# A change to a kernel

A Trainium2 kernel in raw Bass. Each change is traced through the code before it is run; then its result is given, and at the end why.

## The inputs

From the reference program:

~~~python
D_MODEL = 1024
BATCH = 1
SEQ = 256
DEPTH = 1
N_META = 16
NORM_EPS = 1e-5
GLA_HEADS = 4
GLA_KEY = D_MODEL // 2
GLA_VAL = D_MODEL
GLA_DK = GLA_KEY // GLA_HEADS
GLA_DV = GLA_VAL // GLA_HEADS
GLA_GATE_RANK = 16
GLA_GATE_NORM = 16.0
GLA_CHUNK = 64
RWKV_HEAD = 64
RWKV_WIDTH = D_MODEL
RWKV_HEADS = RWKV_WIDTH // RWKV_HEAD
RWKV_DECAY_RANK = 64
RWKV_A_RANK = 64
RWKV_GATE_RANK = 160
RWKV_GN_EPS = 64e-5
N_EXPERTS = 32
TOP_K = 4
D_EXPERT = D_MODEL
SWIGLU_LIMIT = 7.0
SWIGLU_ALPHA = 1.702
IN_SPLITS = (GLA_KEY, GLA_KEY, GLA_VAL, GLA_VAL, GLA_GATE_RANK,
             RWKV_WIDTH, RWKV_WIDTH, RWKV_WIDTH, RWKV_DECAY_RANK, RWKV_A_RANK, RWKV_GATE_RANK,
             D_MODEL, D_MODEL)
D_IN = sum(IN_SPLITS)
kernel_name = 'hybrid_gla_rwkv7_moe_block'
~~~

The reference program's inputs, by name, type and shape:

~~~text
x: float32 [1, 256, 1024]
meta_tokens: float32 [16, 1024]
norm_mix_g: float32 [1, 1024]
w_in: float32 [1, 1024, 8496]
w_gla_a2: float32 [1, 16, 512]
b_gla_a: float32 [1, 512]
gla_norm_g: float32 [1, 256]
w_gla_o: float32 [1, 1024, 1024]
mu_r: float32 [1, 1024]
mu_k: float32 [1, 1024]
mu_v: float32 [1, 1024]
mu_w: float32 [1, 64]
mu_a: float32 [1, 64]
mu_g: float32 [1, 160]
w_decay2: float32 [1, 64, 1024]
b_decay: float32 [1, 1024]
w_a2: float32 [1, 64, 1024]
b_a: float32 [1, 1024]
w_gate2: float32 [1, 160, 1024]
k_k: float32 [1, 1024]
k_a: float32 [1, 1024]
r_k: float32 [1, 16, 64]
ln_x_g: float32 [1, 1024]
ln_x_b: float32 [1, 1024]
w_rwkv_o: float32 [1, 1024, 1024]
w_out: float32 [1, 1024, 1024]
norm_ffn_g: float32 [1, 1024]
w_router: float32 [1, 1024, 32]
b_router: float32 [1, 32]
w_exp_gu: float32 [1, 32, 1024, 2048]
b_exp_gu: float32 [1, 32, 2048]
w_exp_down: float32 [1, 32, 1024, 1024]
b_exp_down: float32 [1, 32, 1024]
norm_final_g: float32 [1024]
~~~

## The kernel

This version passes the check below. Parts that the changes do not touch are left out, as marked.

~~~python
import concourse.bass as bass
from concourse import mybir
from contextlib import ExitStack
import numpy as np
P = 128
D = 1024
SEQ = 256
N_META = 16
T = SEQ + N_META
KC = D // P
CHUNK = 64
PAD = -N_META % CHUNK
NCHUNK = (T + PAD) // CHUNK
TP = NCHUNK * CHUNK
GH, GDK, GDV = 4, 128, 256
HEAD = 64
NORM_EPS = 1e-5
RWKV_GN_EPS = 64e-5
GATE_NORM = 16.0
DECAY_SCALE = float(np.exp(-0.5))
NE = 32
TOPK = 4
FE = 1024
LIMIT = 7.0
ALPHA = 1.702
SLOTS = 64
BLOCKS = SEQ // SLOTS
ITEMS = NE + SEQ * TOPK // SLOTS + 1
PIECE = 4096
RING = 6
TILE = 32
LEVELS = 5
PARAMS = {}
# ... lines 34 to 37 left out
    PARAMS[_name] = _at
    _at += _n
NPARAM = _at
MU = PARAMS["mu_r"]
CONSTS = {}
# ... lines 43 to 47 left out
NCONST = _at
MOE_CONSTS = {}
# ... lines 50 to 53 left out
NMOE_CONST = _at
def constants():
# ... lines 56 to 66 left out
    slots = np.tile(np.arange(SLOTS)[None, :], (P, 2))
# ... lines 68 to 71 left out
def block_kernel(nc, A):
    f32, i32, u32 = mybir.dt.float32, mybir.dt.int32, mybir.dt.uint32
    ALU, ACT, AX = mybir.AluOpType, mybir.ActivationFunctionType, mybir.AxisListType
    ds = bass.ds
    with ExitStack() as ctx:
        ctx.enter_context(nc.allow_non_contiguous_dma("rows of a piece"))
        FLOATS = 53000
        arena = ctx.enter_context(nc.sbuf_tensor("arena", [P, FLOATS], f32))
        ps = ctx.enter_context(nc.psum_tensor("ps", [P, 8 * 512], f32))
        sems = {}
        def sem(name):
            if name not in sems:
                sems[name] = ctx.enter_context(nc.semaphore(name))
            return sems[name]
        def at(off, *shape):
            n = int(np.prod(shape))
            assert off + n <= FLOATS
            v = arena[:, off:off + n]
            if len(shape) == 2:
                v = v.rearrange("p (a b) -> p a b", a=shape[0])
            elif len(shape) == 3:
                v = v.rearrange("p (a b c) -> p a b c", a=shape[0], b=shape[1])
            return v
        def bank(b, *shape):
            n = int(np.prod(shape))
            v = ps[:, 512 * b:512 * b + n]
            if len(shape) == 2:
                v = v.rearrange("p (a b) -> p a b", a=shape[0])
            elif len(shape) == 3:
                v = v.rearrange("p (a b c) -> p a b c", a=shape[0], b=shape[1])
            return v
        used = [0]
        def take(n):
            used[0] += n
            return used[0] - n
        ring = [take(PIECE) for _ in range(RING)]
        o_h, o_u = take(KC * T), take(KC * T)
# ... lines 109 to 112 left out
        o_gv, o_ra, o_rk, o_rr, o_rv = (take(KC * TP) for _ in range(5))
        o_const, o_par, o_om = take(NCONST), take(NPARAM), take(NPARAM - MU)
        o_coefg, o_coefr, o_sg = take(GH * NCHUNK), take(KC * NCHUNK), take(2 * T)
        eps = at(take(4), 4)
        o_x = take(FLOATS - used[0])
        hT, uT = at(o_h, KC, T), at(o_u, KC, T)
        gq, gk, gv = at(o_late, GH, TP), at(o_gk, GH, TP), at(o_gv, KC, TP)
        ra, rb, rk, rr, rv = (at(o, KC, TP) for o in (o_ra, o_rb, o_rk, o_rr, o_rv))
        late_rows = at(o_late, 4 * SEQ // CHUNK, TP)
        def late(n):
            if isinstance(n, int) and n == NCHUNK:
                return at(o_late + 4 * SEQ // CHUNK * TP, 4 * SEQ // CHUNK, CHUNK)
            return late_rows[:, :, ds(CHUNK * n, CHUNK)]
        def in_rows(x):
            return x.rearrange("p u (b t) -> p u b t", t=CHUNK)
        def by_unit(n):
            return late(n).rearrange("p (u b) t -> p u b t", u=4)
        par = at(o_par, NPARAM)
        om = at(o_om, NPARAM - MU)
        def pcol(name, m=0, n=P):
            return par[0:n, PARAMS[name] + m:PARAMS[name] + m + 1]
        def omcol(name, m=0, n=P):
            c = PARAMS[name] - MU + m
            return om[0:n, c:c + 1]
        def const(name, n):
            return at(o_const + CONSTS[name], n)
        ident, ones, half_ones = const("ident", P), const("ones", P), const("half_ones", P)
# ... lines 140 to 146 left out
        def piece(j, n, w):
            return at(ring[j], n, w)
# ... lines 149 to 151 left out
        GA = slice(32, 48)
# ... lines 153 to 171 left out
        r_sig = at(o_h, 2 * 4 * SEQ // CHUNK, CHUNK)
        g_std = at(o_x + 2 * D, GH, SEQ)
        rv_sq, rs1 = at(o_rv, KC, T), at(o_rk, T)
        h2T, u2T, rs2 = hT[:, :, N_META:], at(o_u, KC, SEQ), at(o_x + 2 * D, SEQ)
        mused = [o_gv]
        def mtake(n):
            mused[0] += n
            assert mused[0] <= o_gv + 5 * KC * TP
            return mused[0] - n
        o_mc = mtake(NMOE_CONST)
        w_r = at(mtake(KC * NE), KC, NE)
        b_r = at(mtake(NE), NE)
        b_dn = at(mtake(D), D)
        assert mused[0] <= o_ra
        mused[0] = o_ra
        u2 = at(mtake(2 * D), 2, D)
        acc = at(mtake(2 * D), 2, D)
        b_gu = at(mtake(2 * FE), 2 * FE)
        g_fin = at(mtake(D), D)
        before = at(o_mc + MOE_CONSTS["before"], P)
        slot_ids = at(o_mc + MOE_CONSTS["slot_ids"], BLOCKS * 2 * SLOTS)
        row_id = at(o_mc + MOE_CONSTS["row_id"], 1)
        ids = at(o_mc + MOE_CONSTS["ids"], P)
        logits, chosen, comb, pos = (at(mtake(2 * NE), 2, NE) for _ in range(4))
        top = at(mtake(16), 2, 8)
        top_i = at(mtake(16), 2, 8)
        top_f = at(mtake(16), 2, 8)
        probs, negmax, psums = at(mtake(8), 2, 4), at(mtake(2), 2), at(mtake(2), 2)
        one_hot, weighted = (at(mtake(2 * TOPK * NE), 2, TOPK, NE) for _ in range(2))
        count, extra, ends, cmp_e, cmp_x = (at(mtake(NE), NE) for _ in range(5))
# ... lines 202 to 213 left out
        def ltake(n):
            lused[0] += n
            assert lused[0] <= o_late + 3 * KC * SEQ
            return lused[0] - n
# ... lines 218 to 225 left out
        class Own:
            def __init__(self, eng, name):
                self.eng, self.sem, self.base, self.n = eng, sem(name), 0, 0
            def done(self, ins):
                ins.then_inc(self.sem, 1)
                self.n += 1
            def wait(self):
                self.eng.wait_ge(self.sem, self.base + self.n)
            def link(self, ins):
                self.done(ins)
                self.wait()
            def enter(self, i, per):
                self.start, self.n, self.per = self.n, 0, per
                self.base = self.start + i * per
            def leave(self, trips):
                assert self.n == self.per, (self.n, self.per)
                self.base, self.n = 0, self.start + trips * self.per
        PRODUCTS = {"h_sumsq": 1, "small_projected": 2, "lora_projected": 8, "gate_projected": 4, "g_sumsq": 1, "y_sum": 1, "y_sumsq": 1, "bonus_sum": 1, "out_gate": 1, "h2_sumsq": 1, "logits": 1, "u2_turned": 2, "h2_turned": 2, "counted": 1, "items_spread": 1, "comb_turned": 1, "dn_bias": 1}
        def product(name, n=1):
            names = list(PRODUCTS)
            return sum(PRODUCTS[x] for x in names[:names.index(name)]) + n
        def credit(eng, *names):
            for name in names:
                eng.sem_inc(sem(name), 1)
        def after(eng, name, n):
            eng.wait_ge(sem(name), n + 1)
        def apart(eng, name):
            eng.sem_inc(sem(name), 1)
        block = ctx.enter_context(nc.Block())
        A_ = A
        @block.sync
        def _(sp):
            sp.dma_start(hT[:, :, :], A_["hT"]).then_inc(sem("h_loaded"), 16)
            sp.dma_start(at(o_const, NCONST), A_["consts"]).then_inc(sem("params_loaded"), 16)
            sp.dma_start(par, A_["params"]).then_inc(sem("params_loaded"), 16)
            sp.dma_start(piece(0, KC, 304), A_["w_small"]).then_inc(sem("slot0"), 16)
            sp.dma_start(w_wa2, A_["w_wa2"]).then_inc(sem("lora_loaded"), 16)
# ... lines 263 to 287 left out
            FREE = {0: 8, 1: 5, 2: 5, 3: 7, 4: 0, 5: 0}
            def first_load(j):
                if FREE[j]:
                    sp.wait_ge(sem(f"slot{j}_free"), FREE[j])
                if j < 4:
                    src = A_["w_gu"][0, 256 * j:256 * j + 256, :].rearrange("(k p) n -> p k n", p=P)
                    sp.dma_start(piece(j, 2, 2048), src).then_inc(sem(f"slot{j}"), 16)
                else:
                    src = A_["w_dn"][0, 512 * (j - 4):512 * (j - 4) + 512, :].rearrange("(k p) n -> p k n", p=P)
                    sp.dma_start(piece(j, 4, 1024), src).then_inc(sem(f"slot{j}"), 16)
# ... lines 298 to 323 left out
        def _(pe):
            mm, tr = nc.tensor.matmul, nc.tensor.transpose
            credit(pe, "act_turned")
            def project(dst, lhs, rhs):
                for k in range(KC):
                    last = mm(dst, lhs(k), rhs(k), start=(k == 0), stop=(k == KC - 1))
                return last
            pe.wait_ge(sem("params_loaded"), 32)
            pe.wait_ge(sem("h_squared"), 1)
            project(bank(0, T), lambda k: ones, lambda k: rv_sq[:, k, :]).then_inc(sem("product"), 1)
# ... lines 334 to 338 left out
            last.then_inc(sem("product"), 1)
            project(bank(2, T), lambda k: small[:, k, 128:256], lambda k: uT[:, k, :]).then_inc(sem("product"), 1)
# ... lines 341 to 349 left out
                   ).then_inc(sem("product"), 1)
# ... lines 351 to 354 left out
                   ).then_inc(sem("product"), 1)
# ... lines 356 to 399 left out
            def fill(u):
                late_half(NCHUNK, 2, 2, 2 * u)
                late_half(NCHUNK, 2, 2, 2 * u + 1)
            def chunk_products(n, sn, c, sc, piece_at=None):
                prep, turn = n is not None, c is not None
                def since(name, k):
                    if not (isinstance(k, int) and k == 0):
                        pe.wait_ge(sem(name), k)
                def turned(b, src):
                    for m, h in pairs:
                        last = mm(bank(b, KC, CHUNK)[h, m, :], src[h, m, :], half_ident[h, :], start=True, stop=True)
                    last.then_inc(sem("turned"), 1)
                def level(l, second):
                    if second:
                        pe.wait_ge(sem("prod_ready"), LEVELS * n + l)
                    else:
                        pe.wait_ge(sem("inv_ready"), LEVELS * n + l)
                    apart(pe, "pe_passed")
                    for m, q in tiles:
                        if second:
                            last = mm(bank(5, KC, TILE)[q, m, :], prod[q, m, :], tileT[q, m, :], start=True, stop=True)
                        else:
                            last = mm(bank(4, KC, TILE)[q, m, :], low_at[q, l - 1, m, :], tile[q, m, :], start=True, stop=True)
                    last.then_inc(sem("step_product" if second else "level_product"), 1)
# ... lines 424 to 441 left out
                    last.then_inc(sem("product"), 1)
# ... lines 443 to 561 left out
            def by_head(src, name):
                for m in range(KC):
                    last = mm(bank(4, KC, SEQ)[:, m, :], half_ones, src[:, m, :], start=True, stop=True)
                last.then_inc(sem("product"), 1)
            def out_unit(odd, u, b0, src):
                w = piece(3 * odd, KC, 512)
                return project(bank(b0, 4, SEQ)[:, u, :], lambda k: w[:, k, P * u:P * u + P], lambda k: src[:, k, real])
# ... lines 569 to 592 left out
            last.then_inc(sem("product"), 1)
            out_unit(1, 2, 0, gv)
            out_unit(1, 3, 0, gv).then_inc(sem("slot3_free"), 1)
            def sum_h2(half):
                pe.wait_ge(sem("h2_squared"), half + 1)
                for k in range(4 * half, 4 * half + 4):
                    last = mm(bank(4, SEQ), ones, rv[:, k, real], start=(k == 0), stop=(k == KC - 1))
                return last
            for n, (src, ready) in ((1, (ra, "r_branch")), (2, (rr, "mixed"))):
                pe.wait_ge(sem(ready), 1)
                for odd, j, first in ((0, 0, 6), (1, 3, 5)):
                    pe.wait_ge(sem(f"slot{j}"), 16 * (first + n))
                    for u in range(4):
                        last = out_unit(odd, u, (0, 4, 0)[n] + 2 * odd, src)
                        if (n, odd, u) == (2, 1, 1):
                            sum_h2(0)
                    last.then_inc(sem(f"slot{j}_free"), 1)
            sum_h2(1).then_inc(sem("product"), 1)
            pe.wait_ge(sem("u2_ready"), KC)
            pe.wait_ge(sem("router_loaded"), 48)
            for blk in range(2):
                for k in range(KC):
                    mm(bank(1, 2, NE)[:, blk, :], u2T[:, k, P * blk:P * blk + P], w_r[:, k, :],
                       start=(k == 0), stop=False)
                last = mm(bank(1, 2, NE)[:, blk, :], ones[0:1, :], b_r[0:1, :], start=False, stop=True)
            last.then_inc(sem("product"), 1)
            for blk in range(2):
                for k in range(KC):
                    last = tr(bank(4 + 2 * blk, KC, P)[:, k, :], u2T[:, k, P * blk:P * blk + P], ident)
                last.then_inc(sem("product"), 1)
            pe.wait_ge(sem("mixed"), 1)
            for blk in range(2):
                if blk:
                    pe.wait_ge(sem("u2_kept"), 1)
                for k in range(KC):
                    last = tr(bank(2 + 2 * blk, KC, P)[:, k, :], h2T[:, k, P * blk:P * blk + P], ident)
                last.then_inc(sem("product"), 1)
            pe.wait_ge(sem("chosen_ready"), 1)
            mm(bank(0, 3, NE)[:, 0, :], before, chosen[:, 0, :], start=True, stop=True)
            mm(bank(0, 3, NE)[:, 1, :], ones, chosen[:, 0, :], start=True, stop=False)
            mm(bank(0, 3, NE)[:, 1, :], before, chosen[:, 1, :], start=False, stop=True)
            mm(bank(0, 3, NE)[:, 2, :], ones, chosen[:, 0, :], start=True, stop=False)
            mm(bank(0, 3, NE)[:, 2, :], ones, chosen[:, 1, :], start=False, stop=True).then_inc(sem("product"), 1)
            def gather(n):
                pe.wait_ge(sem("gather_ready"), n)
                for blk in range(2):
                    for half in range(2):
                        last = mm(bank(2, 512)[64 * half:64 * half + 64, :], gat[:, blk, :],
                                  u2[:, blk, 512 * half:512 * half + 512], start=(blk == 0), stop=(blk == 1))
                last.then_inc(sem("gathered"), 1)
            def turn_x(n):
                pe.wait_ge(sem("xg_ready"), n)
                for q in range(4):
                    last = tr(bank(3, 4, P)[:, q, :], xg[:, P * q:P * q + P], ident)
                last.then_inc(sem("x_turned"), 1)
            def scatter():
                for blk in range(2):
                    for half in range(2):
                        h = slice(64 * half, 64 * half + 64)
                        last = mm(bank(4 + 2 * blk + half, 512), scatT[h, blk, :], ye[h, :], start=True, stop=True)
                last.then_inc(sem("scattered"), 1)
            pe.wait_ge(sem("h2_kept"), 1)
            gather(1)
            turn_x(1)
            pe.wait_ge(sem("extra_items"), 1)
            mm(bank(0, 2, P)[:, 0, :], bc_e, ident, start=True, stop=True)
            mm(bank(0, 2, P)[:, 1, :], bc_b, ident, start=True, stop=True).then_inc(sem("product"), 1)
            pe.wait_ge(sem("comb_ready"), 1)
            for blk in range(2):
                last = tr(bank(1, 2, P)[0:NE, blk, :], comb[:, blk, :], ident)
            last.then_inc(sem("product"), 1)
            pe.wait_ge(sem("combT_ready"), 1)
            pe.wait_ge(sem("h2_kept"), 2)
            pe.wait_ge(sem("u2_kept"), 2)
            pe.wait_ge(sem("moe_loaded"), 48)
            for blk in range(2):
                for half in range(2):
                    last = mm(bank(4 + 2 * blk + half, 512), combT[0:NE, blk, :], b_dn[0:NE, 512 * half:512 * half + 512],
                              start=True, stop=True)
            last.then_inc(sem("product"), 1)
# ... lines 673 to 725 left out
        def _(act):
# ... lines 727 to 733 left out
            act.wait_ge(sem("product"), product("h_sumsq", 1))
# ... lines 735 to 739 left out
                    act.wait_ge(sem("product"), product("small_projected", n + 1))
# ... lines 741 to 752 left out
                act.wait_ge(sem("product"), product("lora_projected", m + 1))
# ... lines 754 to 757 left out
                act.wait_ge(sem("product"), product("gate_projected", h + 1))
# ... lines 759 to 803 left out
            def chunk_copies(n, sn, c, sc, piece_at=None):
                prep, turn = n is not None, c is not None
                def copy(dst, src, needed, k, ready):
                    act.wait_ge(sem(needed), k)
                    apart(act, "act_passed")
                    f(dst, src, ACT.Copy).then_inc(sem(ready), 1)
                def keep_late(n, b):
                    f(late(n)[:, 8 * b:8 * b + 8, :], bank(b, 8, CHUNK), ACT.Copy).then_inc(sem("late_evacuated"), 1)
# ... lines 812 to 825 left out
                if not prep:
                    act.wait_ge(sem("product"), product("g_sumsq", 1))
                    f(g_std, bank(2, GH, SEQ), ACT.Sqrt, scale=1.0 / GDV, bias=eps[:, 0:1]).then_inc(sem("g_std"), 1)
                    act.wait_ge(sem("late_projected"), NCHUNK + 1)
                    keep_late(NCHUNK, 0)
# ... lines 831 to 865 left out
            act.wait_ge(sem("slot2_free"), 5)
            f(late(NCHUNK)[:, 8:16, :], bank(1, 8, CHUNK), ACT.Copy).then_inc(sem("late_evacuated"), 1)
            act.wait_ge(sem("state_ready"), NCHUNK)
            act.dma_start(w_gate2[:, 0, :], A_["w_gate2"][0:128, :]).then_inc(sem("gate2_loaded"), 16)
            act.dma_start(w_gate2[0:32, 1, :], A_["w_gate2"][128:160, :]).then_inc(sem("gate2_loaded"), 16)
            act.wait_ge(sem("y_centred"), 1)
            f(sq, ra[:, :, real], ACT.Square).then_inc(sem("y_squared"), 1)
            act.wait_ge(sem("late_evacuated"), 13)
            f(late(2), late(2), ACT.Sigmoid)
            f(late(3), late(3), ACT.Sigmoid).then_inc(sem("gates_ready"), 1)
            act.wait_ge(sem("product"), product("y_sumsq", 1))
            f(rk[:, :, real], bank(4, KC, SEQ), ACT.Sqrt, scale=1.0 / HEAD, bias=eps[:, 1:2]).then_inc(sem("y_std"), 1)
            act.dma_start(hT[:, :, :], A_["hT"]).then_inc(sem("h_loaded"), 16)
            f(late(4), late(4), ACT.Sigmoid)
            f(late(5), late(5), ACT.Sigmoid).then_inc(sem("gates_ready"), 1)
# ... lines 881 to 883 left out
            ins.then_inc(sem("y_affine"), 1)
            act.wait_ge(sem("slot3_free"), 5)
            act.dma_start(w_r[:, :, :], A_["w_router"]).then_inc(sem("router_loaded"), 16)
            act.dma_start(b_r[0:1, :], A_["b_router"]).then_inc(sem("router_loaded"), 16)
            act.dma_start(at(o_mc, NMOE_CONST), A_["moe_consts"]).then_inc(sem("router_loaded"), 16)
            act.dma_start(b_dn[0:NE, :], A_["b_dn"]).then_inc(sem("moe_loaded"), 16)
            for half in range(2):
                us = slice(4 * half, 4 * half + 4)
                act.wait_ge(sem("h2_ready"), half + 1)
                f(rv[:, us, real], h2T[:, us, :], ACT.Square).then_inc(sem("h2_squared"), 1)
            act.wait_ge(sem("product"), product("h2_sumsq", 1))
            f(rs2, bank(4, SEQ), ACT.Sqrt, scale=1.0 / D, bias=eps[:, 0:1]).then_inc(sem("h2_std"), 1)
            act.wait_ge(sem("product"), product("h2_sumsq", 1))
            act.wait_ge(sem("b_gu_cleared"), 1)
            act.dma_start(b_gu[0:NE, :], A_["b_gu"]).then_inc(sem("moe_loaded"), 16)
            act.dma_start(g_fin[:, :], A_["norm_final_g"].broadcast_to((P, D))).then_inc(sem("moe_loaded"), 16)
            act.wait_ge(sem("top_ready"), 1)
            for blk in range(2):
                own.link(f(negmax[:, blk:blk + 1], top[:, blk, 0:1], ACT.Copy, scale=-1.0))
                ins = f(probs[:, blk, :], top[:, blk, 0:TOPK], ACT.Exp, bias=negmax[:, blk:blk + 1],
                        accum_out=psums[:, blk:blk + 1])
                ins.then_inc(sem("probs_ready"), 1)
            for blk in range(2):
                act.wait_ge(sem("product"), product("u2_turned", blk + 1))
                f(u2[:, blk, :], bank(4 + 2 * blk, D), ACT.Copy).then_inc(sem("u2_kept"), 1)
            for blk in range(2):
                act.wait_ge(sem("product"), product("h2_turned", blk + 1))
                f(acc[:, blk, :], bank(2 + 2 * blk, D), ACT.Copy).then_inc(sem("h2_kept"), 1)
            def keep_x(n):
                act.wait_ge(sem("gathered"), n)
                f(xg, bank(2, 512), ACT.Copy).then_inc(sem("xg_ready"), 1)
                act.wait_ge(sem("x_turned"), n)
                f(xT.rearrange("p a b c -> p (a b c)"), bank(3, 512), ACT.Copy).then_inc(sem("x_ready"), 1)
            keep_x(1)
            act.wait_ge(sem("product"), product("comb_turned", 1))
            f(combT[0:NE, :, :], bank(1, 2, P)[0:NE, :, :], ACT.Copy).then_inc(sem("combT_ready"), 1)
            act.wait_ge(sem("items_ready"), 1)
            n_items = act.value_load(nitems.bitcast(i32)[0:1, 0:1], min_val=NE, max_val=ITEMS)
            with act.Fori(0, n_items) as w:
                act.wait_ge(sem("gate_clamped"), w + 1)
                f(h_sig, h_gate, ACT.Sigmoid, scale=ALPHA).then_inc(sem("gate_sigmoid"), 1)
                keep_x(w + 2)
                act.wait_ge(sem("scat_turned"), w + 1)
                f(scatT.rearrange("p a b -> p (a b)"), bank(4, 2 * P), ACT.Copy).then_inc(sem("scatT_ready"), 1)
                after(act, "act_turned", w + 1)
                f(actT.rearrange("p a b c -> p (a b c)"), bank(2, 512), ACT.Copy).then_inc(sem("actT_ready"), 1)
                act.wait_ge(sem("slot5_free"), w + 1)
                f(ye, bank(3, 512), ACT.Copy).then_inc(sem("ye_ready"), 1)
            after(act, "acc_added", n_items + 1)
            for blk in range(2):
                own.done(f(fin[:, blk, :], acc[:, blk, :], ACT.Square, accum_out=fss[:, blk:blk + 1]))
            own.wait()
            f(frs, fss, ACT.Sqrt, scale=1.0 / D, bias=eps[:, 0:1]).then_inc(sem("final_std"), 1)
        @block.vector
        def _(dve):
# ... lines 939 to 943 left out
            done(v.memset(eps[:, 1:2], RWKV_GN_EPS))
            own.wait()
            v.memset(eps[:, 2:3], 1.0).then_inc(sem("dve_eps"), 1)
            dve.wait_ge(sem("params_loaded"), 32)
            v.tensor_scalar(om, par[:, MU:], -1.0, 1.0, ALU.mult, ALU.add).then_inc(sem("one_minus"), 1)
            dve.wait_ge(sem("h_std"), 1)
            link(v.reciprocal(rs1, rs1))
# ... lines 951 to 966 left out
            dve.wait_ge(sem("gate_min_read"), GH)
            own.wait()
            link(v.tensor_tensor(gq[:, :, PAD:], g_min, g_abs, ALU.subtract))
            for h in range(GH):
                done(v.tensor_tensor_scan(gk[:, h, :], scan_mask, gq[:, h, :], 0.0, ALU.mult, ALU.add))
            own.wait()
            def chunks_of(x, n):
                return x.rearrange("p n (c t) -> p (n c) t", t=CHUNK)
            def spread(x, n):
                return chunks_of(x, n)[:, :, CHUNK // 2 - 1:CHUNK // 2].broadcast_to((P, n * NCHUNK, CHUNK))
            def boundary(dst, x, n):
                by = x.rearrange("p n (c t) -> p n c t", t=CHUNK)
                link(v.tensor_tensor(dst.rearrange("p n (c o) -> p n c o", o=1), by[:, :, :, CHUNK - 1:CHUNK],
                                     by[:, :, :, CHUNK // 2 - 1:CHUNK // 2], ALU.subtract))
                link(v.tensor_tensor(dst[:, :, 0:NCHUNK - 1].rearrange("p n (c o) -> p n c o", o=1),
                                     dst[:, :, 0:NCHUNK - 1].rearrange("p n (c o) -> p n c o", o=1),
                                     by[:, :, 1:, CHUNK // 2 - 1:CHUNK // 2], ALU.add))
# ... lines 984 to 1050 left out
            def over_units(x):
                return x.broadcast_to((P, KC, TILE))
# ... lines 1053 to 1094 left out
            def double(n, l):
                dve.wait_ge(sem("step_product"), LEVELS * n + l)
                link(v.tensor_tensor(tileT, bank(5, KC, TILE), tileT, ALU.add))
                v.transpose(tile.rearrange("p a b -> p (a b)"), tileT.rearrange("p a b -> p (a b)")
                            ).then_inc(sem("inv_ready"), 1)
# ... lines 1100 to 1120 left out
            for n in range(2):
                done(v.tensor_tensor(late(n), late(n), r_sig[:, 16 * n:16 * n + 16, :], ALU.mult))
            own.wait()
            for n in range(2):
                out = in_rows(gv[:, 4 * n:4 * n + 4, real])
# ... lines 1126 to 1128 left out
            ins.then_inc(sem("g_branch"), 1)
            dve.wait_ge(sem("product"), product("y_sum", 1))
            v.scalar_tensor_tensor(ra[:, :, real], bank(4, KC, SEQ), -1.0 / HEAD, ra[:, :, real], ALU.mult, ALU.add
                                   ).then_inc(sem("y_centred"), 1)
            dve.wait_ge(sem("y_std"), 1)
            dve.wait_ge(sem("y_centred"), 1)
            link(v.reciprocal(rk[:, :, real], rk[:, :, real]))
            v.tensor_tensor(ra[:, :, real], ra[:, :, real], rk[:, :, real], ALU.mult).then_inc(sem("y_normed"), 1)
            dve.wait_ge(sem("product"), product("bonus_sum", 1))
            v.tensor_tensor(rv[:, :, real], bank(4, KC, SEQ), rv[:, :, real], ALU.mult).then_inc(sem("bonus_done"), 1)
            dve.wait_ge(sem("y_affine"), 1)
            dve.wait_ge(sem("bonus_done"), 1)
            link(v.tensor_tensor(ra[:, :, real], ra[:, :, real], rv[:, :, real], ALU.add))
            dve.wait_ge(sem("product"), product("out_gate", 1))
            v.tensor_tensor(ra[:, :, real], bank(4, KC, SEQ), ra[:, :, real], ALU.mult).then_inc(sem("r_branch"), 1)
            dve.wait_ge(sem("gates_ready"), 2)
            for odd, j, first in ((0, 0, 6), (1, 3, 5)):
# ... lines 1146 to 1148 left out
            for odd, j, first in ((0, 0, 7), (1, 3, 6)):
# ... lines 1150 to 1153 left out
                if odd == 0:
                    done(ins)
            ins.then_inc(sem("mixed"), 1)
            dve.wait_ge(sem("h_loaded"), 32)
            for odd, j, first in ((0, 0, 8), (1, 3, 7)):
                us = slice(4 * odd, 4 * odd + 4)
                dve.wait_ge(sem(f"slot{j}_free"), first)
                v.tensor_tensor(h2T[:, us, :], bank(2 * odd, 4, SEQ), h2T[:, us, :], ALU.add).then_inc(sem("h2_ready"), 1)
            v.memset(b_gu, 0.0).then_inc(sem("b_gu_cleared"), 1)
            dve.wait_ge(sem("h2_std"), 1)
            link(v.reciprocal(rs2, rs2))
            dve.wait_ge(sem("h2_ready"), 2)
            for k in range(KC):
                v.scalar_tensor_tensor(u2T[:, k, :], h2T[:, k, :], pcol("norm_ffn_g", k), rs2, ALU.mult, ALU.mult
                                       ).then_inc(sem("u2_ready"), 1)
            for x in (h_up, h_gate, scatT, ye, item_b[:, 0:NE]):
                done(v.memset(x, 0.0))
            dve.wait_ge(sem("router_loaded"), 48)
            done(v.tensor_copy(item_e[:, 0:NE], ids[:, 0:NE]))
            dve.wait_ge(sem("product"), product("logits", 1))
            link(v.tensor_copy(logits, bank(1, 2, NE)))
            for blk in range(2):
                done(v.max(top[:, blk, :], logits[:, blk, :]))
            own.wait()
            for blk in range(2):
                ins = v.max_index(top_i.bitcast(u32)[:, blk, :], top[:, blk, :], logits[:, blk, :])
# ... lines 1180 to 1182 left out
            dve.wait_ge(sem("top_ready"), 1)
            own.wait()
            link(v.tensor_copy(top_f, top_i.bitcast(u32)))
            for blk in range(2):
                for k in range(TOPK):
                    done(v.tensor_scalar(one_hot[:, blk, k, :], ids[:, 0:NE], top_f[:, blk, k:k + 1], None, ALU.is_equal))
            own.wait()
            link(v.tensor_tensor(weighted[:, :, 0:2, :], one_hot[:, :, 0:2, :], one_hot[:, :, 2:4, :], ALU.add))
            v.tensor_tensor(chosen.rearrange("p a (b e) -> p a b e", b=1), weighted[:, :, 0:1, :], weighted[:, :, 1:2, :],
                            ALU.add).then_inc(sem("chosen_ready"), 1)
            dve.wait_ge(sem("chosen_ready"), 1)
            dve.wait_ge(sem("product"), product("counted", 1))
            link(v.scalar_tensor_tensor(pos, bank(0, 3, NE)[:, 0:2, :], 1.0, chosen, ALU.add, ALU.mult))
            done(v.tensor_scalar(pos, pos, -1.0, None, ALU.add))
            link(v.tensor_copy(count, bank(0, 3, NE)[:, 2, :]))
            for blk in range(2):
                ins = v.tensor_scalar(gat[:, blk, :], slot_ids[:, 0:SLOTS], pos[:, blk, 0:1], None, ALU.is_equal)
                if blk == 0:
# ... lines 1201 to 1214 left out
            link(v.tensor_scalar(bc_e, ones, item_eb[:, 0:1], None, ALU.mult))
            v.tensor_scalar(bc_b, ones, item_eb[:, 1:2], None, ALU.mult).then_inc(sem("extra_items"), 1)
            link(v.tensor_scalar(nitems[:, 1:2], ends[:, NE - 1:NE], float(NE), None, ALU.add))
            done(v.tensor_copy(nitems.bitcast(i32)[:, 0:1], nitems[:, 1:2]))
            dve.wait_ge(sem("product"), product("items_spread", 1))
            done(v.tensor_copy(item_e[:, NE:], bank(0, 2, P)[:, 0, :]))
            link(v.tensor_scalar(item_b[:, NE:], bank(0, 2, P)[:, 1, :], float(2 * SLOTS), None, ALU.mult))
# ... lines 1222 to 1225 left out
            for blk in range(2):
                done(v.tensor_scalar(probs[:, blk, :], probs[:, blk, :], psums[:, blk:blk + 1], None, ALU.mult))
            own.wait()
            for blk in range(2):
                for k in range(TOPK):
                    done(v.tensor_scalar(weighted[:, blk, k, :], one_hot[:, blk, k, :], probs[:, blk, k:k + 1], None, ALU.mult))
            own.wait()
            link(v.tensor_tensor(one_hot[:, :, 0:2, :], weighted[:, :, 0:2, :], weighted[:, :, 2:4, :], ALU.add))
            v.tensor_tensor(comb.rearrange("p a (b e) -> p a b e", b=1), one_hot[:, :, 0:1, :], one_hot[:, :, 1:2, :],
# ... lines 1235 to 1237 left out
            def item(w):
                e = dve.value_load(item_ei.bitcast(i32)[0:1, ds(w, 1)], min_val=0, max_val=NE - 1)
                first = dve.value_load(item_bi.bitcast(i32)[0:1, ds(w, 1)], min_val=0, max_val=(BLOCKS - 1) * 2 * SLOTS)
                return e, first
            def select_tokens(e, first):
                for blk in range(2):
                    ins = v.tensor_scalar(gat[:, blk, :], slot_ids[:, ds(first, SLOTS)], pos[:, blk, ds(e, 1)], None,
                                          ALU.is_equal)
                ins.then_inc(sem("gather_ready"), 1)
            def select_results(w, e, first):
                for blk in range(2):
                    v.tensor_scalar(scat[:, blk, :], slot_ids[:, ds(first, 2 * SLOTS)], pos[:, blk, ds(e, 1)],
                                    comb[:, blk, ds(e, 1)], ALU.is_equal, ALU.mult)
                v.tensor_scalar(sel, row_id[:, 0:1].broadcast_to((P, SLOTS)), item_e[:, ds(w, 1)], None, ALU.is_equal
                                ).then_inc(sem("select_ready"), 1)
# ... lines 1253 to 1255 left out
            dve.wait_ge(sem("product"), product("dn_bias", 1))
            dve.wait_ge(sem("h2_kept"), 2)
# ... lines 1258 to 1261 left out
            def add_scattered(n):
                dve.wait_ge(sem("scattered"), n)
                for q in range(4):
                    part = acc.rearrange("p a (h d) -> p (a h) d", h=2)[:, q, :]
                    ins = v.tensor_tensor(part, bank(4 + q, 512), part, ALU.add)
                ins.then_inc(sem("acc_added"), 1)
# ... lines 1268 to 1286 left out
            dve.wait_ge(sem("final_std"), 1)
            v.reciprocal(frs, frs).then_inc(sem("final_rstd"), 1)
            dve.wait_ge(sem("final_rstd"), 1)
            for blk in range(2):
                v.scalar_tensor_tensor(fin[:, blk, :], acc[:, blk, :], frs[:, blk:blk + 1], g_fin, ALU.mult, ALU.mult
                                       ).then_inc(sem("final_ready"), 1)
        @block.gpsimd
        def _(pool):
            g = nc.gpsimd
            pool.wait_ge(sem("factors_done"), 1)
            def chunk_extras(n):
                cols = ds(CHUNK * n, CHUNK)
                if not isinstance(n, int):
                    pool.wait_ge(sem("g_increment"), n)
                g.tensor_copy(g_v, gv[:, :, cols])
                g.tensor_copy(g_k, gk[:, :, cols])
                g.tensor_copy(g_q, gq[:, :, cols]).then_inc(sem("staged_pool"), 1)
                pool.wait_ge(sem("low_ready"), n + 1)
                for l in range(1, LEVELS):
                    ins = g.tensor_tensor(low_at[:, l - 1, :, :], low, levels[:, l:l + 1, :].broadcast_to((P, KC, TILE)),
                                          ALU.mult)
                ins.then_inc(sem("level_ready"), 1)
                pool.wait_ge(sem("g_scores_read"), n + 1)
                apart(pool, "pool_passed")
                g.affine_select(out=g_a[0:64, :, :], in_=g_a[0:64, :, :], compare_op=ALU.is_ge, fill=0.0, base=0,
                                pattern=[[0, GH], [1, CHUNK]], channel_multiplier=-1).then_inc(sem("g_a_ready"), 1)
            chunk_extras(0)
            with pool.Fori(1, NCHUNK) as n:
                chunk_extras(n)
def kernel(**inputs):
    import concourse.bacc as _bacc
    from concourse import mybir as _mybir
    from concourse.bass_utils import run_bass_kernel_spmd as _run
    x = {k: np.asarray(v) for k, v in inputs.items()}
    f = {k: (v[0] if k not in ("x", "meta_tokens", "norm_final_g") else v) for k, v in x.items()}
    def kmajor(w):
        return np.ascontiguousarray(w.reshape(KC, P, -1).transpose(1, 0, 2))
    w_in = f["w_in"]
    names = ("gq", "gk", "gv", "gr", "ga", "rr", "rk", "rv", "rw", "ra", "rg", "gate_gla", "gate_rwkv")
    sizes = (512, 512, 1024, 1024, 16, 1024, 1024, 1024, 64, 64, 160, 1024, 1024)
    ends = np.cumsum(sizes)
    W = {n: w_in[:, e - s:e] for n, s, e in zip(names, sizes, ends)}
    def units(v):
        v = np.asarray(v).reshape(-1)
        if v.size % P:
            v = np.concatenate([v, np.zeros(-v.size % P, v.dtype)])
        return v.reshape(-1, P).T
    consts, moe_consts = constants()
    mid = [W[n][:, 512 * j:512 * j + 512] for n in ("gr", "gate_gla", "gate_rwkv") for j in range(2)]
    mid += [f[n][:, 512 * j:512 * j + 512] for n in ("w_gla_o", "w_rwkv_o", "w_out") for j in range(2)]
    f["mu_wa"] = np.concatenate([f["mu_w"], f["mu_a"]], -1)
    arrays = {
        "hT": kmajor(np.concatenate([x["meta_tokens"], x["x"][0]], 0).T),
        "consts": consts,
        "moe_consts": moe_consts,
        "params": np.ascontiguousarray(np.concatenate([units(f[n]) for n in PARAMS], 1)),
        "w_small": kmajor(np.concatenate([W[n] for n in ("rw", "ra", "rg", "ga")], 1)),
        "w_gla_a2": f["w_gla_a2"], "w_wa2": np.concatenate([f["w_decay2"], f["w_a2"]], 0), "w_gate2": f["w_gate2"],
        "w_gla": np.stack([kmajor(np.concatenate([W["gq"][:, P * h:P * h + P], W["gk"][:, P * h:P * h + P],
                                                  W["gv"][:, GDV * h:GDV * h + GDV]], 1)) for h in range(GH)]),
        "w_rwkv": np.stack([kmajor(np.concatenate([W[n][:, P * m:P * m + P] for n in ("rk", "rr", "rv")], 1))
                            for m in range(KC)]),
        "w_mid": np.stack([kmajor(w) for w in mid]),
        "w_router": kmajor(f["w_router"]),
        "b_router": f["b_router"].reshape(1, NE),
        "w_gu": f["w_exp_gu"], "b_gu": f["b_exp_gu"], "w_dn": f["w_exp_down"], "b_dn": f["b_exp_down"],
        "norm_final_g": f["norm_final_g"].reshape(1, D),
    }
    nc = _bacc.Bacc("TRN2", target_bir_lowering=False, num_devices=1)
    ins, aps = {}, {}
    for name, a in arrays.items():
        a = np.ascontiguousarray(a)
        ins[f"in_{name}"] = a
        aps[name] = nc.dram_tensor(f"in_{name}", a.shape, _mybir.dt.from_np(a.dtype), kind="ExternalInput").ap()
    aps["out"] = nc.dram_tensor("out_0", (SEQ, D), _mybir.dt.float32, kind="ExternalOutput").ap()
    block_kernel(nc, aps)
    r = _run(nc, [ins], core_ids=[0])
    return r.results[0]["out_0"].reshape(1, SEQ, D)
~~~

## The check

Each version is built for the chip and then run in the instruction-level simulator with its race detector on. The run must end, and the outputs must be finite and agree with the reference within bounds. A version can fail by a data race, a semaphore race, a deadlock, NaN or inf, wrong values, a read of memory that it has not written, or a refusal by the build. The simulator fills memory that was never written with NaN and refuses most reads of bytes that still belong to an earlier tile. The race detector takes semaphore waits and drains, with what follows from them, as order. Queue order serves between TensorE's matmuls and transposes, except in the row-tile case below; on another engine it does not order a compute instruction's write after an earlier compute instruction's read, whatever the distance. It also counts as data races, when nothing orders them, two engines on one PSUM bank and 32-partition quadrant, reads included; two matmuls from different row tiles of one tiling mode into one bank and quadrant; and two Pool instructions in which different Q7 cores both read or both write the same 16 partitions, the cores being counted from each operand's start partition. A wait on an engine's compute instruction covers its earlier compute instructions. Most reads of SBUF or PSUM bytes last written under another tensor's name are refused, padding included.

## Change 1, to the kernel above

~~~diff
--- before.py
+++ after.py
@@ -172,7 +172,8 @@
         r_sig = at(o_h, 2 * 4 * SEQ // CHUNK, CHUNK)
         g_std = at(o_x + 2 * D, GH, SEQ)
         rv_sq, rs1 = at(o_rv, KC, T), at(o_rk, T)
-        h2T, u2T, rs2 = hT[:, :, N_META:], at(o_u, KC, SEQ), at(o_x + 2 * D, SEQ)
+        h2T = hT[:, :, N_META:]
+        g_ffn = at(o_u, D)
         mused = [o_gv]
         def mtake(n):
             mused[0] += n
@@ -193,6 +194,7 @@
         row_id = at(o_mc + MOE_CONSTS["row_id"], 1)
         ids = at(o_mc + MOE_CONSTS["ids"], P)
         logits, chosen, comb, pos = (at(mtake(2 * NE), 2, NE) for _ in range(4))
+        rs2 = at(mtake(2), 2)
         top = at(mtake(16), 2, 8)
         top_i = at(mtake(16), 2, 8)
         top_f = at(mtake(16), 2, 8)
@@ -240,7 +242,7 @@
             def leave(self, trips):
                 assert self.n == self.per, (self.n, self.per)
                 self.base, self.n = 0, self.start + trips * self.per
-        PRODUCTS = {"h_sumsq": 1, "small_projected": 2, "lora_projected": 8, "gate_projected": 4, "g_sumsq": 1, "y_sum": 1, "y_sumsq": 1, "bonus_sum": 1, "out_gate": 1, "h2_sumsq": 1, "logits": 1, "u2_turned": 2, "h2_turned": 2, "counted": 1, "items_spread": 1, "comb_turned": 1, "dn_bias": 1}
+        PRODUCTS = {"h_sumsq": 1, "small_projected": 2, "lora_projected": 8, "gate_projected": 4, "g_sumsq": 1, "y_sum": 1, "y_sumsq": 1, "bonus_sum": 1, "out_gate": 1, "logits": 1, "h2_sumsq": 1, "h2_turned": 2, "counted": 1, "items_spread": 1, "comb_turned": 1, "dn_bias": 1}
         def product(name, n=1):
             names = list(PRODUCTS)
             return sum(PRODUCTS[x] for x in names[:names.index(name)]) + n
@@ -593,11 +595,22 @@
             last.then_inc(sem("product"), 1)
             out_unit(1, 2, 0, gv)
             out_unit(1, 3, 0, gv).then_inc(sem("slot3_free"), 1)
-            def sum_h2(half):
+            def route(half):
+                ks = range(4 * half, 4 * half + 4)
+                pe.wait_ge(sem("h2_ready"), half + 1)
+                for blk in range(2):
+                    for k in ks:
+                        logits_ = mm(bank(4 + blk, NE), h2T[:, k, P * blk:P * blk + P], w_r[:, k, :],
+                                     start=(k == 0), stop=(k == KC - 1))
+                if half:
+                    logits_.then_inc(sem("product"), 1)
                 pe.wait_ge(sem("h2_squared"), half + 1)
-                for k in range(4 * half, 4 * half + 4):
-                    last = mm(bank(4, SEQ), ones, rv[:, k, real], start=(k == 0), stop=(k == KC - 1))
-                return last
+                for blk in range(2):
+                    for k in ks:
+                        squares = mm(bank(6 + blk, 1), rv[:, k, CHUNK + P * blk:CHUNK + P * blk + P], ones[:, 0:1],
+                                     start=(k == 0), stop=(k == KC - 1))
+                if half:
+                    squares.then_inc(sem("product"), 1)
             for n, (src, ready) in ((1, (ra, "r_branch")), (2, (rr, "mixed"))):
                 pe.wait_ge(sem(ready), 1)
                 for odd, j, first in ((0, 0, 6), (1, 3, 5)):
@@ -605,34 +618,20 @@
                     for u in range(4):
                         last = out_unit(odd, u, (0, 4, 0)[n] + 2 * odd, src)
                         if (n, odd, u) == (2, 1, 1):
-                            sum_h2(0)
+                            pe.wait_ge(sem("w_r_scaled"), 1)
+                            route(0)
                     last.then_inc(sem(f"slot{j}_free"), 1)
-            sum_h2(1).then_inc(sem("product"), 1)
-            pe.wait_ge(sem("u2_ready"), KC)
-            pe.wait_ge(sem("router_loaded"), 48)
+            route(1)
             for blk in range(2):
                 for k in range(KC):
-                    mm(bank(1, 2, NE)[:, blk, :], u2T[:, k, P * blk:P * blk + P], w_r[:, k, :],
-                       start=(k == 0), stop=False)
-                last = mm(bank(1, 2, NE)[:, blk, :], ones[0:1, :], b_r[0:1, :], start=False, stop=True)
-            last.then_inc(sem("product"), 1)
-            for blk in range(2):
-                for k in range(KC):
-                    last = tr(bank(4 + 2 * blk, KC, P)[:, k, :], u2T[:, k, P * blk:P * blk + P], ident)
-                last.then_inc(sem("product"), 1)
-            pe.wait_ge(sem("mixed"), 1)
-            for blk in range(2):
-                if blk:
-                    pe.wait_ge(sem("u2_kept"), 1)
-                for k in range(KC):
-                    last = tr(bank(2 + 2 * blk, KC, P)[:, k, :], h2T[:, k, P * blk:P * blk + P], ident)
+                    last = tr(bank(2 * blk, KC, P)[:, k, :], h2T[:, k, P * blk:P * blk + P], ident)
                 last.then_inc(sem("product"), 1)
             pe.wait_ge(sem("chosen_ready"), 1)
-            mm(bank(0, 3, NE)[:, 0, :], before, chosen[:, 0, :], start=True, stop=True)
-            mm(bank(0, 3, NE)[:, 1, :], ones, chosen[:, 0, :], start=True, stop=False)
-            mm(bank(0, 3, NE)[:, 1, :], before, chosen[:, 1, :], start=False, stop=True)
-            mm(bank(0, 3, NE)[:, 2, :], ones, chosen[:, 0, :], start=True, stop=False)
-            mm(bank(0, 3, NE)[:, 2, :], ones, chosen[:, 1, :], start=False, stop=True).then_inc(sem("product"), 1)
+            mm(bank(4, 3, NE)[:, 0, :], before, chosen[:, 0, :], start=True, stop=True)
+            mm(bank(4, 3, NE)[:, 1, :], ones, chosen[:, 0, :], start=True, stop=False)
+            mm(bank(4, 3, NE)[:, 1, :], before, chosen[:, 1, :], start=False, stop=True)
+            mm(bank(4, 3, NE)[:, 2, :], ones, chosen[:, 0, :], start=True, stop=False)
+            mm(bank(4, 3, NE)[:, 2, :], ones, chosen[:, 1, :], start=False, stop=True).then_inc(sem("product"), 1)
             def gather(n):
                 pe.wait_ge(sem("gather_ready"), n)
                 for blk in range(2):
@@ -651,7 +650,8 @@
                         h = slice(64 * half, 64 * half + 64)
                         last = mm(bank(4 + 2 * blk + half, 512), scatT[h, blk, :], ye[h, :], start=True, stop=True)
                 last.then_inc(sem("scattered"), 1)
-            pe.wait_ge(sem("h2_kept"), 1)
+            pe.wait_ge(sem("u2_ready"), 2)
+            pe.wait_ge(sem("h2_kept"), 2)
             gather(1)
             turn_x(1)
             pe.wait_ge(sem("extra_items"), 1)
@@ -662,8 +662,6 @@
                 last = tr(bank(1, 2, P)[0:NE, blk, :], comb[:, blk, :], ident)
             last.then_inc(sem("product"), 1)
             pe.wait_ge(sem("combT_ready"), 1)
-            pe.wait_ge(sem("h2_kept"), 2)
-            pe.wait_ge(sem("u2_kept"), 2)
             pe.wait_ge(sem("moe_loaded"), 48)
             for blk in range(2):
                 for half in range(2):
@@ -884,31 +882,34 @@
             ins.then_inc(sem("y_affine"), 1)
             act.wait_ge(sem("slot3_free"), 5)
             act.dma_start(w_r[:, :, :], A_["w_router"]).then_inc(sem("router_loaded"), 16)
-            act.dma_start(b_r[0:1, :], A_["b_router"]).then_inc(sem("router_loaded"), 16)
+            act.dma_start(b_r, A_["b_router"].broadcast_to((P, NE))).then_inc(sem("router_loaded"), 16)
             act.dma_start(at(o_mc, NMOE_CONST), A_["moe_consts"]).then_inc(sem("router_loaded"), 16)
             act.dma_start(b_dn[0:NE, :], A_["b_dn"]).then_inc(sem("moe_loaded"), 16)
+            act.wait_ge(sem("slot2_free"), 5)
+            act.dma_start(g_ffn, A_["norm_ffn_g"].broadcast_to((P, D))).then_inc(sem("g_ffn_loaded"), 16)
             for half in range(2):
                 us = slice(4 * half, 4 * half + 4)
                 act.wait_ge(sem("h2_ready"), half + 1)
                 f(rv[:, us, real], h2T[:, us, :], ACT.Square).then_inc(sem("h2_squared"), 1)
             act.wait_ge(sem("product"), product("h2_sumsq", 1))
-            f(rs2, bank(4, SEQ), ACT.Sqrt, scale=1.0 / D, bias=eps[:, 0:1]).then_inc(sem("h2_std"), 1)
+            f(rs2, bank(6, 2, 512)[:, :, 0:1].rearrange("p a b -> p (a b)"), ACT.Sqrt, scale=1.0 / D, bias=eps[:, 0:1]
+              ).then_inc(sem("h2_std"), 1)
             act.wait_ge(sem("product"), product("h2_sumsq", 1))
             act.wait_ge(sem("b_gu_cleared"), 1)
             act.dma_start(b_gu[0:NE, :], A_["b_gu"]).then_inc(sem("moe_loaded"), 16)
             act.dma_start(g_fin[:, :], A_["norm_final_g"].broadcast_to((P, D))).then_inc(sem("moe_loaded"), 16)
+            act.wait_ge(sem("h2_rstd"), 1)
+            for blk in range(2):
+                act.wait_ge(sem("product"), product("h2_turned", blk + 1))
+                f(u2[:, blk, :], bank(2 * blk, D), ACT.Copy, scale=rs2[:, blk:blk + 1]).then_inc(sem("u2_scaled"), 1)
+            for blk in range(2):
+                f(acc[:, blk, :], bank(2 * blk, D), ACT.Copy).then_inc(sem("h2_kept"), 1)
             act.wait_ge(sem("top_ready"), 1)
             for blk in range(2):
                 own.link(f(negmax[:, blk:blk + 1], top[:, blk, 0:1], ACT.Copy, scale=-1.0))
                 ins = f(probs[:, blk, :], top[:, blk, 0:TOPK], ACT.Exp, bias=negmax[:, blk:blk + 1],
                         accum_out=psums[:, blk:blk + 1])
                 ins.then_inc(sem("probs_ready"), 1)
-            for blk in range(2):
-                act.wait_ge(sem("product"), product("u2_turned", blk + 1))
-                f(u2[:, blk, :], bank(4 + 2 * blk, D), ACT.Copy).then_inc(sem("u2_kept"), 1)
-            for blk in range(2):
-                act.wait_ge(sem("product"), product("h2_turned", blk + 1))
-                f(acc[:, blk, :], bank(2 + 2 * blk, D), ACT.Copy).then_inc(sem("h2_kept"), 1)
             def keep_x(n):
                 act.wait_ge(sem("gathered"), n)
                 f(xg, bank(2, 512), ACT.Copy).then_inc(sem("xg_ready"), 1)
@@ -1154,24 +1155,24 @@
                 if odd == 0:
                     done(ins)
             ins.then_inc(sem("mixed"), 1)
+            dve.wait_ge(sem("router_loaded"), 48)
+            g_cols = par[:, PARAMS["norm_ffn_g"]:PARAMS["norm_ffn_g"] + KC].rearrange("p (k n) -> p k n", n=1)
+            v.tensor_tensor(w_r, w_r, g_cols.broadcast_to((P, KC, NE)), ALU.mult).then_inc(sem("w_r_scaled"), 1)
             dve.wait_ge(sem("h_loaded"), 32)
             for odd, j, first in ((0, 0, 8), (1, 3, 7)):
                 us = slice(4 * odd, 4 * odd + 4)
                 dve.wait_ge(sem(f"slot{j}_free"), first)
                 v.tensor_tensor(h2T[:, us, :], bank(2 * odd, 4, SEQ), h2T[:, us, :], ALU.add).then_inc(sem("h2_ready"), 1)
-            v.memset(b_gu, 0.0).then_inc(sem("b_gu_cleared"), 1)
-            dve.wait_ge(sem("h2_std"), 1)
-            link(v.reciprocal(rs2, rs2))
-            dve.wait_ge(sem("h2_ready"), 2)
-            for k in range(KC):
-                v.scalar_tensor_tensor(u2T[:, k, :], h2T[:, k, :], pcol("norm_ffn_g", k), rs2, ALU.mult, ALU.mult
-                                       ).then_inc(sem("u2_ready"), 1)
             for x in (h_up, h_gate, scatT, ye, item_b[:, 0:NE]):
                 done(v.memset(x, 0.0))
-            dve.wait_ge(sem("router_loaded"), 48)
             done(v.tensor_copy(item_e[:, 0:NE], ids[:, 0:NE]))
+            dve.wait_ge(sem("h2_std"), 1)
+            v.reciprocal(rs2, rs2).then_inc(sem("h2_rstd"), 1)
+            dve.wait_ge(sem("h2_rstd"), 1)
             dve.wait_ge(sem("product"), product("logits", 1))
-            link(v.tensor_copy(logits, bank(1, 2, NE)))
+            for blk in range(2):
+                done(v.scalar_tensor_tensor(logits[:, blk, :], bank(4 + blk, NE), rs2[:, blk:blk + 1], b_r, ALU.mult, ALU.add))
+            own.wait()
             for blk in range(2):
                 done(v.max(top[:, blk, :], logits[:, blk, :]))
             own.wait()
@@ -1192,9 +1193,9 @@
                             ALU.add).then_inc(sem("chosen_ready"), 1)
             dve.wait_ge(sem("chosen_ready"), 1)
             dve.wait_ge(sem("product"), product("counted", 1))
-            link(v.scalar_tensor_tensor(pos, bank(0, 3, NE)[:, 0:2, :], 1.0, chosen, ALU.add, ALU.mult))
+            link(v.scalar_tensor_tensor(pos, bank(4, 3, NE)[:, 0:2, :], 1.0, chosen, ALU.add, ALU.mult))
             done(v.tensor_scalar(pos, pos, -1.0, None, ALU.add))
-            link(v.tensor_copy(count, bank(0, 3, NE)[:, 2, :]))
+            link(v.tensor_copy(count, bank(4, 3, NE)[:, 2, :]))
             for blk in range(2):
                 ins = v.tensor_scalar(gat[:, blk, :], slot_ids[:, 0:SLOTS], pos[:, blk, 0:1], None, ALU.is_equal)
                 if blk == 0:
@@ -1313,6 +1314,10 @@
             chunk_extras(0)
             with pool.Fori(1, NCHUNK) as n:
                 chunk_extras(n)
+            pool.wait_ge(sem("g_ffn_loaded"), 16)
+            for blk in range(2):
+                pool.wait_ge(sem("u2_scaled"), blk + 1)
+                g.tensor_tensor(u2[:, blk, :], u2[:, blk, :], g_ffn, ALU.mult).then_inc(sem("u2_ready"), 1)
 def kernel(**inputs):
     import concourse.bacc as _bacc
     from concourse import mybir as _mybir
@@ -1349,6 +1354,7 @@
         "w_mid": np.stack([kmajor(w) for w in mid]),
         "w_router": kmajor(f["w_router"]),
         "b_router": f["b_router"].reshape(1, NE),
+        "norm_ffn_g": f["norm_ffn_g"].reshape(1, D),
         "w_gu": f["w_exp_gu"], "b_gu": f["b_exp_gu"], "w_dn": f["w_exp_down"], "b_dn": f["b_exp_down"],
         "norm_final_g": f["norm_final_g"].reshape(1, D),
     }
~~~

### Trace

1. The diff in order. `rs2` becomes a 2-float `mtake` buffer, `u2T` goes, and `g_ffn` is placed at `o_u`. `PRODUCTS` puts `logits` before `h2_sumsq` and drops `u2_turned`. PE: `route(half)` writes banks 4 to 7, the transposes go to banks 0 to 3, the counts to bank 4, and the waits before `gather(1)` change. ACT: `b_r` is broadcast, `g_ffn` is loaded, `rs2` is read from banks 6 and 7, and `u2` and `acc` are copied from banks 0 to 3 ahead of the `probs` block. DVE: `w_r` is scaled, `b_gu`'s memset and the `u2T` loop go, the memsets move up, and `logits` is formed from banks 4 and 5. Pool multiplies `u2` by `g_ffn`. Host: `norm_ffn_g` is added.

2. Places. Relative to `o_ra`: `u2` 0..2048, `acc` ..4096, `b_gu` ..6144, `g_fin` ..7168, the four 64-float arrays ..7424, `rs2` 7424..7426. With TP = 320, one of the five arrays is 2560 floats, so `rr` is 5120..7680 and `rv` 7680..10240. Does ACT's `rs2` write meet a PE read of `rr`? ACT waits for `product("h2_sumsq", 1)`, attached to the last matmul of `route(1)`, behind all `out_unit` calls on `rr`. The Trainium skill's PSUM page has matmuls complete in program order, so those reads are over. `one_hot` and `weighted` (7486..7998) touch `rv` squares, but DVE writes them after `h2_std`, which follows the same product.

3. Product counts. The prefix through `out_gate` is 1+2+8+4+1+1+1+1+1 = 20. `logits` is 21, `h2_sumsq` 22, `h2_turned` 23 and 24, `counted` 25. PE issues logits then squares in `route(1)`, then two transpose sets, then the counts. The numbers agree with the issue order.

4. `route(0)` runs at (n, odd, u) = (2, 1, 1). Are banks 4 to 7 free? The n = 1 outputs sat there; PE has waited on `mixed`, whose increment is DVE's last instruction of that pass, and a wait covers DVE's earlier ones. The open groups are logits in banks 4 and 5 and squares in 6 and 7, one per bank, with `start` only at k = 0 and `stop` only at k = 7. Between the halves PE writes banks 2 and 3 only. No group's bits are cleared by another.

5. Operands of `route`. `h2T[:, k, 128 columns]` is stationary and `w_r[:, k, :]` moving, giving 128 by 32 as wanted. The squares use `rv` from column 64 + 128·blk; PAD + N_META = 64, so blk 1 ends at 320, the end of the row. The output is `bank(6 + blk, 1)`, one fp32 column, summed against `ones[:, 0:1]`. Values are right.

6. `w_r` scaling. DVE waits for `router_loaded` 48, the full count of all three router DMAs. PE waits for `w_r_scaled` 1 before its first read. Does this wait close a circle? ACT issues those DMAs after `slot3_free` 5, which PE's g-branch unit gives before the n = 1 loop. No circle here.

7. Transposes to banks 0 to 3. DVE last reads them in its two `h2_ready` additions; `route(1)` waits for `h2_ready` 2 first. `counted` overwrites bank 4 after `chosen_ready`, which follows DVE's logits reads. `gather(1)` writes bank 2 after `h2_kept` 2. `dn_bias` on bank 6 comes after ACT's `rs2` read, through `combT_ready`. These are ordered.

8. The `u2` chain. ACT copies with `scale=rs2` after `h2_rstd`, Pool waits for `u2_scaled` and `g_ffn_loaded` 16, and PE waits for `u2_ready` 2. Pool's operands are all in SBUF, so its PSUM ban is kept. `norm_ffn_g` is (1, D) on the host and broadcast to 128 rows. `g_ffn` covers part of `uT`; ACT waits for `slot2_free` 5 first, and the PE lines that count to 5 are left out.

9. The moved memsets. `item_b`, `item_e` and the others are placed in left-out lines. They formerly ran after `h2_std` and now only after DVE's second `h2_ready` increment, while ACT may be squaring into `rv`. If `item_e` or `item_b` lies past `cmp_x` (which ends at 8158, with `rv`'s unit 1 real part at 8064..8320), that would be an unordered overlap. The printed lines do not give the address, so this stays a possibility.

10. Removed DVE block and the waits that go with it. `u2_ready` has new increments on Pool and `u2_kept` has no printed waiter left. The third removed name is `b_gu_cleared`, incremented by the deleted `v.memset(b_gu, 0.0).then_inc(sem("b_gu_cleared"), 1)`. Is its waiter gone too? The ACT hunk keeps, as context, `act.wait_ge(sem("b_gu_cleared"), 1)` right before the `b_gu` DMA. No added line increments that semaphore and no printed one does. It stays 0 and the wait needs 1.

11. Following that. ACT gives `h2_std`, passes the product wait at 22, then stands at `b_gu_cleared`. The `b_gu` and `g_fin` DMAs are never issued, so `moe_loaded` stays at 16 of 48. ACT never gives `u2_scaled` or `h2_kept`. Pool stands at `u2_scaled` 1. PE finishes both transposes and, after `chosen_ready`, the counts (25), then stands at `u2_ready` 2. DVE goes on past `counted` until it needs a result of ACT (`h2_kept` 2 at the latest). Nothing can release ACT. Could a credit at the start supply it? The printed credit is `credit(pe, "act_turned")`; a hidden increment of `b_gu_cleared` would have let the former DMA run ahead of the memset it was meant to follow, so none is expected.

12. Weighing. The missing increment stops ACT on every schedule. The early memsets are a race only if the hidden addresses overlap `rv`; that would be met sooner, but it is not shown. The uncleared rows 32 to 127 of `b_gu` are never reached. The forecast is a run that stops with ACT waiting for `b_gu_cleared`.

Verdict before the run: it deadlocks (chance of passing: 3 in 100).

### Result

The version deadlocked.

~~~text
DeadlockException: Deadlock detected!
simulate(): machine quiescent with 19 timeline(s) still parked — deadlock:
  core 0 I-162: parked on SemWait { wait: SyncWait { sync_type: semaphore, id: 115, ant_name: Some("items_ready"), wait_mode: sem_ge_imm, wait_value: Some(1), wait_reg: None }, receive_overhead_ns: 0 }
  core 0 I-2735: parked on SemWait { wait: SyncWait { sync_type: semaphore, id: 185, ant_name: Some("u2_ready"), wait_mode: sem_ge_imm, wait_value: Some(2), wait_reg: None }, receive_overhead_ns: 12 }
  core 0 I-3484: parked on SemWait { wait: SyncWait { sync_type: semaphore, id: 232, ant_name: Some("b_gu_cleared"), wait_mode: sem_ge_imm, wait_value: Some(1), wait_reg: None }, receive_overhead_ns: 4 }
  core 0 I-4311: parked on SemWait { wait: SyncWait { sync_type: semaphore, id: 122, ant_name: Some("product"), wait_mode: sem_ge_imm, wait_value: Some(26), wait_reg: None }, receive_overhead_ns: 7 }
[cut]
~~~

## Trying a fix

Step 10 found it. The message parks I-3484 on `b_gu_cleared` 1 (ACT), leaving PE at `u2_ready` 2 and DVE at `product` 26, `items_spread`; the rest is cut. A repair owes the clearing memset and its increment after the second `h2_ready` addition, since `b_gu` overlaps `rr`.

~~~diff
--- before.py
+++ after.py
@@ -1164,4 +1164,5 @@
                 dve.wait_ge(sem(f"slot{j}_free"), first)
                 v.tensor_tensor(h2T[:, us, :], bank(2 * odd, 4, SEQ), h2T[:, us, :], ALU.add).then_inc(sem("h2_ready"), 1)
+            v.memset(b_gu, 0.0).then_inc(sem("b_gu_cleared"), 1)
             for x in (h_up, h_gate, scatT, ye, item_b[:, 0:NE]):
                 done(v.memset(x, 0.0))
~~~

ACT gets its one increment, and `slot3_free` 7 orders the memset after PE's last `rr` read. The increment bypasses `own`, so no count moves. The moved memsets remain a risk: `route(0)` has finished with `rv` units 0 to 3 by then, but a hidden buffer past relative 9024 would meet ACT's second squares. The new Pool chain and the `g_ffn` load over `uT` are also untested. A pass is likelier than not. Chance of passing: 77 in 100.

The patched version passed the check.

The pass confirms that the run ends with correct outputs and that the early memsets and the Pool chain hold in the checker; it was not run on a chip. The patch cures the fault by restoring one deleted line. Of the change it takes back only that deletion, and no second place needs mending. The forecast's doubt about a buffer past 9024 was a guess at left-out addresses, and no such race appeared.

## Why change 1 failed

The deciding rule comes from the code: a wait for at least 1 on a semaphore that starts at 0 needs an increment that some engine still issues. Before the change, the memset of `b_gu` gave it, and the wait kept the DMA into `b_gu[0:NE, :]` behind the clearing of all 128 rows.

A chip would hang too (not run): the Trainium skill's page on debugging hangs names unsatisfiable semaphore waits as a cause.

The trace in hindsight. The forecast was right. Step 10 decided it, and step 11 followed it to the engines that stand behind ACT.

Step 4 is false in "Between the halves PE writes banks 2 and 3 only": units 2 and 3 of `bank(2, 4, SEQ)` start at float 512, so they fill bank 3 only. Step 2 is false in having `one_hot` touch the squares: it ends at 7742 and the squares of unit 0 start at 7744, so of the two only `weighted` (7742..7998) does. Step 11 is false in "until it needs a result of ACT": DVE first needs PE's `items_spread`, product 26, as the message likely shows.

Step 9 is false in naming `rv`'s unit 1 as unordered: DVE's second addition waits for `slot3_free` 7, and by then PE has waited for `h2_squared` 1 and read units 0 to 3 in `route(0)`, so only the squares of units 4 to 7, from relative 9024 on, could meet the memsets. The rest of its doubt about the early memsets rested on left-out addresses; the patched version keeps them ahead of the `h2_std` wait and passes, which settles it for the checker only. Step 8 rested on left-out lines for `slot2_free`. Step 11 guessed that no hidden line increments `b_gu_cleared`; the deadlock confirms this.

To carry over. When a change deletes an instruction that carries `.then_inc(...)`, search every engine for the waits on that semaphore. If the instruction is put back at another place, check which live buffer its bytes overlap at the new time.
